# Attention value product: both halves of the split probabilities in one matmul, with the half-width row buffers regrouped into pairs

A Trainium2 kernel in Tile, reviewed for correctness before it was run.

## The reference

~~~python
import jax, jax.numpy as jnp
from jax import lax
import numpy as np
D_MODEL = 1024
BATCH = 1
SEQ = 1024
DEPTH = 2
A_HEADS = 4
A_KEY_DIM = 128
A_VAL_DIM = 128
A_KEY_WIDTH = A_HEADS * A_KEY_DIM
A_WIDTH = A_HEADS * A_VAL_DIM
HGRN_CHUNK = 64
B_WIDTH = D_MODEL - A_WIDTH
B_BLOCKS = 8
B_BLOCK_DIM = B_WIDTH // B_BLOCKS
B_CONV = 4
RG_C = 8.0
C_HEADS = 16
C_HEAD_DIM = D_MODEL // C_HEADS
Q_BLOCK = 128
D_FF = 2816
FFN_CONV = 3
EPS = 1e-6
N_EVEN = (DEPTH + 1) // 2
N_ODD = DEPTH // 2
EVEN_SIZES = (A_KEY_WIDTH, A_KEY_WIDTH, A_WIDTH, A_WIDTH, B_WIDTH, B_WIDTH)
EVEN_IN = sum(EVEN_SIZES)
ODD_SIZES = (D_MODEL, D_MODEL, D_MODEL, C_HEADS)
ODD_IN = sum(ODD_SIZES)
kernel_name = 'hybrid_hgrn2_rglru_fox_convffn'
def rms_norm(x, gain):
    xf = x.astype(jnp.float32)
    y = xf * lax.rsqrt(jnp.mean(xf * xf, axis=-1, keepdims=True) + EPS)
    return (y * gain.astype(jnp.float32)).astype(x.dtype)
def split_cols(t, sizes):
    return jnp.split(t, list(np.cumsum(sizes)[:-1]), axis=-1)
def causal_dwconv(x, w, b):
    K, C = w.shape
    y = lax.conv_general_dilated(x, w[:, None, :].astype(x.dtype), window_strides=(1,),
                                 padding=[(K - 1, 0)], dimension_numbers=('NWC', 'WIO', 'NWC'),
                                 feature_group_count=C)
    return y + b.astype(x.dtype)
def hgrn2_mix(q, f_logit, v, g, lb, norm_gain):
    Bsz, T, _ = q.shape
    N = T // HGRN_CHUNK
    def heads(t, d):
        return t.reshape(Bsz, N, HGRN_CHUNK, A_HEADS, d).transpose(0, 3, 1, 2, 4)
    forget = lb + (1.0 - lb) * jax.nn.sigmoid(f_logit.astype(jnp.float32))
    qh = heads(jax.nn.silu(q.astype(jnp.float32)), A_KEY_DIM)
    kh = heads(1.0 - forget, A_KEY_DIM)
    bcum = jnp.cumsum(heads(jnp.log(forget), A_KEY_DIM), axis=3)
    vh = heads(v.astype(jnp.float32), A_VAL_DIM)
    b_last = bcum[:, :, :, -1:]
    q_dec = qh * jnp.exp(bcum)
    scores = jnp.einsum('bhnck,bhnsk->bhncs', q_dec, kh * jnp.exp(-bcum))
    causal = jnp.tril(jnp.ones((HGRN_CHUNK, HGRN_CHUNK), dtype=bool))
    scores = jnp.where(causal, scores, 0.0)
    o_intra = jnp.einsum('bhncs,bhnsv->bhncv', scores, vh)
    chunk_upd = jnp.einsum('bhnck,bhncv->bhnkv', kh * jnp.exp(b_last - bcum), vh)
    chunk_dec = jnp.exp(b_last[:, :, :, 0])
    def step(S, inp):
        dec, upd = inp
        return dec[..., None] * S + upd, S
    S0 = jnp.zeros((Bsz, A_HEADS, A_KEY_DIM, A_VAL_DIM), jnp.float32)
    _, S_prev = lax.scan(step, S0, (jnp.moveaxis(chunk_dec, 2, 0), jnp.moveaxis(chunk_upd, 2, 0)))
    S_prev = jnp.moveaxis(S_prev, 0, 2)
    o = o_intra + jnp.einsum('bhnck,bhnkv->bhncv', q_dec, S_prev)
    o = o.transpose(0, 2, 3, 1, 4).reshape(Bsz, T, A_HEADS, A_VAL_DIM)
    o = o * lax.rsqrt(jnp.mean(o * o, axis=-1, keepdims=True) + EPS)
    o = o * norm_gain.astype(jnp.float32).reshape(A_HEADS, A_VAL_DIM)
    return o.reshape(Bsz, T, A_WIDTH) * jax.nn.sigmoid(g.astype(jnp.float32))
def block_diag(x, w, b):
    xb = x.reshape(x.shape[0], x.shape[1], B_BLOCKS, B_BLOCK_DIM)
    return jnp.einsum('btni,nij->btnj', xb, w.astype(jnp.float32)).reshape(x.shape) + b.astype(jnp.float32)
def rglru_mix(x_br, y_br, conv_w, conv_b, wa, ba, wx, bx, lam):
    xf = causal_dwconv(x_br, conv_w, conv_b).astype(jnp.float32)
    r = jax.nn.sigmoid(block_diag(xf, wa, ba))
    i = jax.nn.sigmoid(block_diag(xf, wx, bx))
    log_a = -RG_C * r * jax.nn.softplus(-lam.astype(jnp.float32))
    a = jnp.exp(log_a)
    u = jnp.sqrt(-jnp.expm1(2.0 * log_a)) * (i * xf)
    def combine(left, right):
        a1, b1 = left
        a2, b2 = right
        return a1 * a2, a2 * b1 + b2
    _, h = lax.associative_scan(combine, (a, u), axis=1)
    return h * jax.nn.gelu(y_br.astype(jnp.float32))
def fox_attention(q, k, v, f_logit):
    Bsz, T, _ = q.shape
    def heads(t):
        return t.astype(jnp.float32).reshape(Bsz, T, C_HEADS, C_HEAD_DIM).transpose(0, 2, 1, 3)
    qh = heads(q) * (C_HEAD_DIM ** -0.5)
    kh, vh = heads(k), heads(v)
    c = jnp.cumsum(jax.nn.log_sigmoid(f_logit.astype(jnp.float32)), axis=1).transpose(0, 2, 1)
    outs = []
    for blk in range(T // Q_BLOCK):
        s0 = blk * Q_BLOCK
        end = s0 + Q_BLOCK
        logits = jnp.einsum('bhqd,bhkd->bhqk', qh[:, :, s0:end], kh[:, :, :end])
        logits = logits + c[:, :, s0:end, None] - c[:, :, None, :end]
        mask = (s0 + jnp.arange(Q_BLOCK))[:, None] >= jnp.arange(end)[None, :]
        p = jax.nn.softmax(jnp.where(mask, logits, -jnp.inf), axis=-1)
        outs.append(jnp.einsum('bhqk,bhkd->bhqd', p, vh[:, :, :end]))
    o = jnp.concatenate(outs, axis=2)
    return o.transpose(0, 2, 1, 3).reshape(Bsz, T, D_MODEL)
def conv_ffn(x, w_up, conv_w, conv_b, w_down):
    hid = causal_dwconv(x @ w_up, conv_w, conv_b)
    gate, val = jnp.split(hid, 2, axis=-1)
    return (jax.nn.gelu(gate) * val) @ w_down
def setup_inputs(seed: int = 0) -> dict:
    key = jax.random.key(seed)
    ks = jax.random.split(key, 20)
    f32 = jnp.float32
    nrm = jax.random.normal
    a0 = jax.random.uniform(ks[11], (N_EVEN, B_WIDTH), f32, 0.9 ** (1.0 / RG_C), 0.999 ** (1.0 / RG_C))
    return {
        'x': nrm(ks[0], (BATCH, SEQ, D_MODEL), f32),
        'norm_gains': 1.0 + 0.1 * nrm(ks[1], (DEPTH, 4, D_MODEL), f32),
        'even_w_in': nrm(ks[2], (N_EVEN, D_MODEL, EVEN_IN), f32) * D_MODEL ** -0.5,
        'hgrn_lb_logits': 0.1 * nrm(ks[3], (DEPTH + 1, A_KEY_WIDTH), f32),
        'hgrn_norm': 1.0 + 0.1 * nrm(ks[4], (N_EVEN, A_WIDTH), f32),
        'rg_conv_w': nrm(ks[5], (N_EVEN, B_CONV, B_WIDTH), f32) * B_CONV ** -0.5,
        'rg_conv_b': 0.01 * nrm(ks[6], (N_EVEN, B_WIDTH), f32),
        'rg_wa': nrm(ks[7], (N_EVEN, B_BLOCKS, B_BLOCK_DIM, B_BLOCK_DIM), f32) * B_BLOCK_DIM ** -0.5,
        'rg_ba': 0.01 * nrm(ks[8], (N_EVEN, B_WIDTH), f32),
        'rg_wx': nrm(ks[9], (N_EVEN, B_BLOCKS, B_BLOCK_DIM, B_BLOCK_DIM), f32) * B_BLOCK_DIM ** -0.5,
        'rg_bx': 0.01 * nrm(ks[10], (N_EVEN, B_WIDTH), f32),
        'rg_lambda': jnp.log(a0) - jnp.log1p(-a0),
        'even_w_out': nrm(ks[12], (N_EVEN, A_WIDTH + B_WIDTH, D_MODEL), f32) * (A_WIDTH + B_WIDTH) ** -0.5,
        'odd_w_in': nrm(ks[13], (N_ODD, D_MODEL, ODD_IN), f32) * D_MODEL ** -0.5,
        'fox_f_bias': jax.random.uniform(ks[14], (N_ODD, C_HEADS), f32, 1.0, 5.0),
        'odd_w_out': nrm(ks[15], (N_ODD, D_MODEL, D_MODEL), f32) * D_MODEL ** -0.5,
        'ffn_w_up': nrm(ks[16], (DEPTH, D_MODEL, 2 * D_FF), f32) * D_MODEL ** -0.5,
        'ffn_conv_w': nrm(ks[17], (DEPTH, FFN_CONV, 2 * D_FF), f32) * FFN_CONV ** -0.5,
        'ffn_conv_b': 0.01 * nrm(ks[18], (DEPTH, 2 * D_FF), f32),
        'ffn_w_down': nrm(ks[19], (DEPTH, D_FF, D_MODEL), f32) * D_FF ** -0.5,
    }
def reference(x, norm_gains, even_w_in, hgrn_lb_logits, hgrn_norm, rg_conv_w, rg_conv_b, rg_wa, rg_ba,
              rg_wx, rg_bx, rg_lambda, even_w_out, odd_w_in, fox_f_bias, odd_w_out,
              ffn_w_up, ffn_conv_w, ffn_conv_b, ffn_w_down):
    lb_all = jnp.cumsum(jax.nn.softmax(hgrn_lb_logits.astype(jnp.float32), axis=0), axis=0)
    for l in range(DEPTH):
        g = norm_gains[l]
        h = rms_norm(x, g[0])
        if l % 2 == 0:
            e = l // 2
            qa, fa, ia, ga, xb, yb = split_cols(h @ even_w_in[e], EVEN_SIZES)
            oa = hgrn2_mix(qa, fa, ia, ga, lb_all[l], hgrn_norm[e])
            ob = rglru_mix(xb, yb, rg_conv_w[e], rg_conv_b[e], rg_wa[e], rg_ba[e], rg_wx[e], rg_bx[e], rg_lambda[e])
            mix = jnp.concatenate([oa, ob], axis=-1).astype(h.dtype) @ even_w_out[e]
        else:
            o = l // 2
            qc, kc, vc, fc = split_cols(h @ odd_w_in[o], ODD_SIZES)
            mix = fox_attention(qc, kc, vc, fc + fox_f_bias[o]).astype(h.dtype) @ odd_w_out[o]
        x = x + rms_norm(mix, g[1])
        h = rms_norm(x, g[2])
        x = x + rms_norm(conv_ffn(h, ffn_w_up[l], ffn_conv_w[l], ffn_conv_b[l], ffn_w_down[l]), g[3])
    return x
_drawn_inputs = setup_inputs
def setup_inputs(seed=0):
    import zlib
    import numpy as np
    out = dict(_drawn_inputs(seed))
    spreads = {}
    factors = {'hgrn_lb_logits': 8.0, 'rg_ba': 34.946, 'rg_bx': 25.755, 'ffn_conv_b': 4.76}
    for name, (base, spread) in spreads.items():
        noise = np.random.default_rng([zlib.crc32(name.encode()), seed]).standard_normal(out[name].shape)
        drawn = base * np.exp(spread * noise) if base else spread * noise
        out[name] = __import__('jax').numpy.asarray(drawn.astype(out[name].dtype))
    for name, factor in factors.items():
        out[name] = (out[name] * factor).astype(out[name].dtype)
    return out
~~~

## The kernel before

This version passed the check below.

Parts that the change does not touch are left out, as marked.

~~~python
from contextlib import ExitStack
import concourse.bass as bass
import concourse.tile as tile
from concourse import mybir
from concourse.masks import make_identity
from concourse._compat import with_exitstack
F32 = mybir.dt.float32
F32R = mybir.dt.float32r
I32 = mybir.dt.int32
BF16 = mybir.dt.bfloat16
U8 = mybir.dt.uint8
AF = mybir.ActivationFunctionType
ALU = mybir.AluOpType
AX = mybir.AxisListType
PSUM = bass.MemoryType.PSUM
DRAM = bass.MemoryType.DRAM
P = 128
D = 1024
T = 1024
KT = D // P
HT = 512
NH = T // HT
DFF = 2816
FT = DFF // P
EPS = 1e-6
NEG = -3.0e38
NSLOT = 23
NHALF = 11
KEY_STEPS, SCORE_STEPS, GATE_STEPS, MIX_STEPS, OUT_STEPS = 26, 8, 14, 20, 20
NORM_STEPS, DOWN_NORM_STEPS, TURN_STEPS = ((36, 46), (36, 30)), (36, 56), 2
AHEAD = 6
HF = FT // 2
PASSES = ((0, 1), (2, 3)), ((0, 1), (2,), (3,))
# ... lines 34 to 54 left out
):
    nc = tc.nc
    act, dve, pe, pool = nc.scalar, nc.vector, nc.tensor, nc.gpsimd
    const = ctx.enter_context(tc.tile_pool(name="const", bufs=1))
    dram = ctx.enter_context(tc.tile_pool(name="dram", bufs=1, space=DRAM))
    small = ctx.enter_context(tc.tile_pool(name="small", bufs=3))
    psp = ctx.enter_context(tc.tile_pool(name="psp", bufs=2, space=PSUM))
    rawp = ctx.enter_context(tc.tile_pool(name="rawp", bufs=3))
    wp = ctx.enter_context(tc.tile_pool(name="wp", bufs=4))
    hpool = ctx.enter_context(tc.tile_pool(name="hpool", bufs=4))
    low = [False]
    pools = {}
    stage = [None]
    def open_stage(**bufs):
        if stage[0] is not None:
            stage[0].close()
        stage[0] = ExitStack()
        pools.clear()
        for name, n in bufs.items():
            pools[name] = stage[0].enter_context(tc.tile_pool(name=name, bufs=n, reuse_waits="tile"))
    def open_rows():
        open_stage(s4=NSLOT, s2=NHALF)
    open_rows()
    def slot(name, shape=(P, D), dt=F32):
        return pools["s4"].tile(list(shape), dt, tag="s4", name=name)
    def half_slot(name, shape=(P, HT), dt=F32):
        return pools["s2"].tile(list(shape), dt, tag="s2", name=name)
    def bank(name):
        return psp.tile([P, HT], F32, tag="b4", name=name, bufs=4)
    def pj():
        return psp.tile([P, HT], F32, tag="pj", name="pj")
    def tr():
        return psp.tile([P, 4, P], F32, tag="tr", name="tr")
    x_rows = [x[0, t * P : (t + 1) * P, :] for t in range(8)]
    out_rows = [out[0, t * P : (t + 1) * P, :] for t in range(8)]
    mids = [
        [dram.tile([P, D], F32, tag=f"mid{i}_{t}", name=f"mid{i}_{t}") for t in range(8)]
        for i in range(3)
    ]
    hidden = [
        {
            nm: [dram.tile([P, n, HT] if n > 1 else [P, HT], F32, tag=f"{nm}_{l}_{f}", name=f"{nm}_{l}_{f}") for f in range(HF)]
            for nm, n in (("a11", 1), ("a2", 2), ("s21", 2), ("s3", 1), ("s4", 1))
        }
        for l in range(2)
    ]
    started = [dram.tile([P, 2, HT], F32, tag=f"started{f}", name=f"started{f}") for f in range(AHEAD)]
    ident = const.tile([P, P], F32, name="ident")
    make_identity(nc, ident)
# ... lines 104 to 106 left out
    def run_later(force=False):
        for it in later:
            it[0] -= 1
        while later:
            due = [it for it in later if force or it[0] <= 0]
            if not due:
                break
            for it in due:
                later.remove(it)
                it[1]()
    def rsqrt(v, n, tagp):
        y = small.tile([P, n], F32, tag=f"ry{n}", name=f"ry_{tagp}")
        c = small.tile([P, n], F32, tag=f"rc{n}", name=f"rc_{tagp}")
# ... lines 120 to 137 left out
    def load_split(src, a, alloc=None):
        b = HT // a
        raw = rawp.tile([P, a, b], F32, tag="raw", name="raw")
        nc.sync.dma_start(out=raw, in_=src)
        if alloc is None:
            hl = wp.tile([P, 2, a, b], F32R, tag="hl", name="hl")
# ... lines 144 to 147 left out
        return hl
    def split(hi, lo, src):
        act.copy(hi, src)
        dve.tensor_tensor(out=lo, in0=src, in1=hi.bitcast(F32), op=ALU.subtract)
    def mm3(o, wh, wl, xh, xl, start, stop, taps=False):
        pe.matmul(o, wh, xh, start=start, stop=False, skip_group_check=taps)
        pe.matmul(o, wh, xl, start=False, stop=False, skip_group_check=taps)
        pe.matmul(o, wl, xh, start=False, stop=stop, skip_group_check=taps)
    def load_cols(w, alloc=None):
        return [load_split(w[i].rearrange("p (k c) -> p k c", k=4), 4, alloc) for i in range(2)]
# ... lines 158 to 166 left out
    def new_half(i):
        return tuple(hpool.tile([P, KT, HT], F32R, tag="hT", name=f"h{s}{i}") for s in "hl")
    def new_h():
        return [new_half(i) for i in range(NH)]
    def rows_cols():
        return [hpool.tile([P, KT, HT], F32, tag="hT", name=f"hb{i}") for i in range(NH)]
    def gain_bcast(l, i):
        gs = []
        for n in range(2):
            g = half_slot(f"gain{l}{i}")
            nc.gpsimd.dma_start(out=g, in_=gains[l, i, n * HT : (n + 1) * HT].partition_broadcast(P))
            gs.append(g)
        return gs
    def root(a, b):
        nv, y, c = (small.tile([P, 1], F32, tag=f"r{t}", name=f"r{t}") for t in "vyc")
# ... lines 182 to 191 left out
    def moments(n, parts):
        if n == 1:
            return root(*parts)
        ss = small.tile([P, n], F32, tag=f"m{n}", name="ss")
# ... lines 196 to 202 left out
    def norm_rows(xts, g, spare=None):
        n = len(xts)
        ss = small.tile([P, n], F32, tag=f"ss{n}", name="ss")
        hts = []
        for i in range(n):
            ht = spare[i] if spare else slot("ht")
            act.activation(out=ht, in_=xts[i], func=AF.Square, accum_out=ss[:, i : i + 1])
            hts.append(ht)
# ... lines 211 to 219 left out
    def turns(ts, hts, h, new=None):
        new = new or tr
        def turn(t, ht, q):
            c0 = (t % 4) * P
            tp = new()
            for k in range(4):
                pe.transpose(tp[:, k, :], ht[:, (4 * q + k) * P : (4 * q + k + 1) * P], ident)
            if not isinstance(h[t // 4], tuple):
                act.copy(h[t // 4][:, 4 * q : 4 * q + 4, c0 : c0 + P], tp)
                return
            hh, hl = h[t // 4]
            split(hh[:, 4 * q : 4 * q + 4, c0 : c0 + P], hl[:, 4 * q : 4 * q + 4, c0 : c0 + P], tp)
        return [lambda t=t, ht=ht, q=q: turn(t, ht, q) for t, ht in zip(ts, hts) for q in range(2)]
    def turn_later(ts, hts, h, n, new=None, gap=TURN_STEPS):
# ... lines 234 to 236 left out
        hts = norm_rows(xts, g)
        turn_later(ts, hts, h, NORM_STEPS[ts[0] // 4][ts[0] // 2 % 2], gap=1 if ts[0] == 6 else TURN_STEPS)
    def tok_proj(half, tiles, wsrc, xsrc, gpost, dst, tail, early, passes=((0, 1, 2, 3),), beside=None, part=None, kept={}, primed=None):
        nk = len(tiles)
        ss0 = small.tile([P, 4], F32, tag="ss0", name="ss0")
        ss1 = small.tile([P, 4], F32, tag="ss1", name="ss1")
        def product(nh, acc, ks):
            for k in ks:
                w = kept[k] if nh and k in kept else load_split(wsrc(k, nh), 1)
                if beside and nh == 0:
                    beside(k)
                at = tiles[k]
                for tt, o in acc.items():
                    ah = at[:, 0, tt * P : (tt + 1) * P]
                    al = at[:, 1, tt * P : (tt + 1) * P]
                    mm3(o, ah, al, w[:, 0, 0], w[:, 1, 0], k == ks[0], k == ks[-1])
                    run_later()
        acc = {tt: bank("dn") for tt in range(4)}
        product(0, acc, range(nk))
        y0, y1 = {}, {}
        for tt in range(4):
            y0[tt] = half_slot("y0")
            act.activation(out=y0[tt], in_=acc[tt], func=AF.Square, accum_out=ss0[:, tt : tt + 1])
            dve.tensor_tensor(out=y0[tt], in0=acc[tt], in1=gpost[0], op=ALU.mult)
        def squares(tts):
            for tt in tts:
                y1[tt] = slot("y1")
                if part:
                    dve.tensor_tensor(out=y1[tt][:, :HT], in0=acc[tt], in1=part[tt], op=ALU.add)
                    acc[tt] = y1[tt][:, :HT]
                junk = half_slot("junk") if len(tts) == 1 else y1[tt][:, HT:]
                act.activation(out=junk, in_=acc[tt], func=AF.Square, accum_out=ss1[:, tt : tt + 1])
        def gains(tts):
            for tt in tts:
                dve.tensor_tensor(out=y1[tt][:, HT:], in0=acc[tt], in1=gpost[1], op=ALU.mult)
        def load_res(tt):
            xt = slot("xt")
            nc.sync.dma_start(out=xt, in_=xsrc[4 * half + tt])
            return xt
        res, rest = {}, []
        for ps in passes:
            if part:
                acc = dict(enumerate([pj(), pj()] + [tr().rearrange("p a b -> p (a b)") for _ in range(2)]))
                product(1, acc, [nk - 1])
            else:
                acc = {tt: bank("dn") for tt in ps}
                product(1, acc, sorted(range(nk), key=lambda k: (k + 0.5 if k < len(kept) else (k - len(kept) + 0.7) * nk / (nk - len(kept)))))
            if early:
                squares(ps)
                if primed and ps == passes[-1]:
                    primed()
                if primed:
                    res = {tt: load_res(tt) for tt in ps}
                gains(ps)
            for n in range(0, len(ps), 2):
                tts = ps[n : n + 2]
                xts, spare = [], []
                last = len(tts) == 1
                if not early:
                    squares(tts)
                if last:
                    gains(tts)
                cols = slice(tts[0], tts[-1] + 1)
                rs = moments(len(tts), [ss0[:, cols], ss1[:, cols]])
                if not early and not last:
                    gains(tts)
                for i, tt in enumerate(tts):
                    xt = res.pop(tt) if tt in res else load_res(tt)
                    y, r = y1[tt], rs[:, i : i + 1]
                    for cs, src in ((slice(0, HT), y0[tt]), (slice(HT, D), y[:, HT:])):
                        dve.scalar_tensor_tensor(
                            out=y[:, cs], in0=src, scalar=r, in1=xt[:, cs], op0=ALU.mult, op1=ALU.add
# ... lines 309 to 322 left out
    def combined(raws, begun, busy=pool):
        a11, a12, a21, a22 = raws
        def split_of(src, eng):
            w = wp.tile([P, 2, 4, P], F32R, tag="hl", name="hl")
# ... lines 327 to 329 left out
        def mixed(eng, a, b, op):
            t = pools["ws"].tile([P, 4, P], F32, tag="ws", name="ws")
# ... lines 332 to 334 left out
        if begun:
            s2 = mixed(dve, s1, a11, ALU.subtract)
            yield split_of(s2, dve)
            yield split_of(s1, dve)
            yield split_of(mixed(busy, a11, a21, ALU.subtract), dve)
            yield split_of(mixed(dve, a12, s2, ALU.subtract), dve)
            yield split_of(a22, dve)
            return
        yield split_of(a11, pool)
        yield split_of(s1, dve)
        s2 = mixed(dve, s1, a11, ALU.subtract)
        yield split_of(s2, dve)
        yield split_of(mixed(dve, a12, s2, ALU.subtract), dve)
        yield split_of(mixed(pool, a11, a21, ALU.subtract), dve)
        yield split_of(a12, pool)
        yield split_of(a22, dve)
    def up(l, hb, load_first, begin_down):
        cw = cws[l]
        def operand(own):
            shape = [P, 2, 4, HT]
            if own:
                return pools["ops"].tile(shape, F32R, tag="ops", name="op")
            return hpool.tile(shape, F32R, tag="hT", name="op")
# ... lines 358 to 360 left out
        def raw(f, s, i, own=None):
            own = "uraw" in pools and (s == 0 or own)
            name = "uraw" if own else "raw"
            t = (pools["uraw"] if own else rawp).tile([P, 4, P], F32, tag=name, name=name)
            nc.sync.dma_start(out=t, in_=w_up[l, s * FT + f, i].rearrange("p (k c) -> p k c", k=4))
            return t
        def tap(name="tap"):
            return pools["tap"].tile([P, HT], F32, tag="tap", name=name)
        def room(name):
            tag = "cc" if name == "c" else "cy"
            return pools[tag].tile([P, T], F32, tag=tag, name=name)
        def product(o, a, b, start):
            for k in range(4):
                mm3(o, a[:, 0, k], a[:, 1, k], b[:, 0, k], b[:, 1, k], start and k == 0, k == 3, True)
                run_later()
        def conv(s, f, c):
            ch = s * FT + f
            y = room("y")
            act.activation(out=y, in_=c, func=AF.Identity, scale=cw[:, 2, ch : ch + 1], bias=cw[:, 3, ch : ch + 1])
            for d in (1, 2):
# ... lines 381 to 391 left out
        for n in range(0, AHEAD, 2):
            ws = [[], []]
            for i in range(2):
                for e, f in enumerate(order[n : n + 2]):
                    a = raw(f, 0, i)
                    w = wp.tile([P, 2, 4, P], F32R, tag="hl", name="hl")
# ... lines 398 to 422 left out
        room2 = pools["ops"].tile([P, 2, 4, HT], F32, tag="ops", name="m")
# ... lines 424 to 475 left out
        for n, f in enumerate(order):
# ... lines 477 to 487 left out
            def ahead():
                nxt.append(next(more))
            c2 = room("c")
            if n < 2:
                y, z, u2, q, c1 = begun[n]
            else:
                y, z, u2, q = pj(), bank("z"), tap("u2"), tap("q")
            def second():
                o = y
# ... lines 497 to 523 left out
            else:
                c1, x, w3 = room("c"), bank("x"), None
                product(y, next(take), b11, True)
                act.copy(x, y)
# ... lines 528 to 547 left out
            act.copy(c2[:, first[0]], y)
            if n == 0 or n + 1 >= AHEAD:
                ahead()
            vl = conv(1, f, c2)
            dve.tensor_tensor(out=gt, in0=gt, in1=vl, op=ALU.mult)
            sums(n, g0, gt, c1)
            g0, ws, early = gt, more, nxt
        open_rows()
    def down(l, xsrc, dst, tail, primed):
        d = hidden[l]
        lo, hi = slice(0, HT), slice(HT, D)
        last = l == 1
        passes = PASSES[last]
        held, tens, kept, t2 = [None] * 4, {}, {}, {}
        made, st = [], {}
        def hold(b):
            held[b] = [hpool.tile([P, 8, HT], F32, tag="hT", name="wd"), None]
        def rest_of(b):
            held[b][1] = slot("we", (P, 2, HT))
            if b // 2 not in tens:
                tens[b // 2] = slot("wf", (P, 2, HT))
        def block(b, k):
            if k < 8:
# ... lines 571 to 579 left out
        def make_t2(k):
            t2[k] = half_slot("t2")
            less(t2[k], b22(k), b11(k))
        def make_t4(k):
            dve.tensor_tensor(out=b21(k), in0=b21(k), in1=b11(k), op=ALU.add)
        products = [
            (lambda k: d["a11"][k], b11, None),
            (lambda k: d["a2"][k][:, 0], b21, lambda k: less(b11(k), b12(k), b11(k))),
            (lambda k: d["s21"][k][:, 0], lambda k: t2[k], make_t2),
            (lambda k: d["s21"][k][:, 1], b11, lambda k: less(b21(k), b21(k), b22(k))),
            (lambda k: d["s4"][k], b22, lambda k: less(b12(k), b22(k), b12(k))),
            (lambda k: d["s3"][k], b12, make_t4),
        ]
        steps = [(n, k, range(4)) for n in range(6) for k in range(HF)]
        steps += [(6 + p, k, tts) for p, tts in enumerate(passes) for k in range(HF)]
        raws = {}
        def fetch(i):
            n, k, tts = steps[i]
            cs = slice(tts[0] * P, (tts[-1] + 1) * P)
            src = products[n][0](k) if n < 6 else d["a2"][k][:, 1, cs]
            if i < 4:
                r = pools["uraw"].tile([P, 4, P], F32, tag="uraw", name="ar").rearrange("p a b -> p (a b)")
            elif i % 2 or i < 8:
                r = rawp.tile([P, HT], F32, tag="raw", name="ar")
            else:
                r = half_slot("ar")
            r = r[:, : cs.stop - cs.start]
            nc.sync.dma_start(out=r, in_=src)
            raws[i] = r
        def keep(k):
            if k < 4 or last:
                if k % 4 == 0:
                    st["keep"] = hpool.tile([P, 4, 2, HT], F32R, tag="hT", name="kept")
                return st["keep"][:, k % 4]
            return slot("kept", (P, 2, HT), F32R) if k < 8 else None
        def make():
            i = len(made)
            if i == len(steps):
                return
            n, k, tts = steps[i]
            if i >= 4:
                for _ in range(2):
                    if rows:
                        b, kk = rows.pop(0)
                        if held[b] is None:
                            hold(b)
                        if kk >= 8 and held[b][1] is None:
                            rest_of(b)
                        load_row(b, kk)
                while st["fetched"] < min(i + 6, len(steps)):
                    fetch(st["fetched"])
                    st["fetched"] += 1
            if n < 6 and products[n][2]:
                products[n][2](k)
            r = raws.pop(i)
            a = st["ring"][:, i % 4] if i < 8 else st["al"][i % 4]
            w_ = r.shape[-1]
            split(a[:, 0, :w_], a[:, 1, :w_], r)
            if n > 6 and k in kept:
                w = kept[k]
            else:
                w = keep(k) if n == 6 else None
                if w is not None:
                    kept[k] = w
                else:
                    w = wp.tile([P, 2, HT], F32R, tag="hl", name="hl")
                src = products[n][1](k) if n < 6 else b21(k)
                split(w[:, 0], w[:, 1], src)
            made.append((a, w))
        def early():
            st["ring"] = hpool.tile([P, 4, 2, HT], F32R, tag="hT", name="ring")
            for i in range(7):
                fetch(i)
            st["fetched"] = 7
            hold(1)
            for k in range(8):
# ... lines 656 to 663 left out
        def run():
            gpost = gain_bcast(l, 3)
            ys = [slot("y") for _ in range(8)]
            st["al"] = [slot("al", (P, 2, HT), F32R) for _ in range(4)]
            sums = [[small.tile([P, 4], F32, tag=f"sq{h}{n}", name=f"sq{h}{n}", bufs=1) for n in range(2)] for h in range(2)]
            done = [0]
            def product(accs, start):
                n, _, tts = steps[done[0]]
                for k in range(HF):
# ... lines 673 to 676 left out
                    for j, i in enumerate(tts):
                        cs = slice(j * P, (j + 1) * P)
                        mm3(accs[i], a[:, 0, cs], a[:, 1, cs], w[:, 0], w[:, 1], start and k == 0, k == HF - 1, True)
                        run_later()
            def square(h, n, i, src):
                act.activation(out=half_slot("junk"), in_=src, func=AF.Square, accum_out=sums[h][n][:, i : i + 1])
            def add(i, cs, o):
                dve.tensor_tensor(out=ys[i][:, cs], in0=o, in1=ys[i][:, cs], op=ALU.add)
            ya = [pj(), pj()] + [tr().rearrange("p a b -> p (a b)") for _ in range(2)]
            product(ya, True)
            for i in range(4):
                act.copy(ys[i][:, lo], ya[i])
            x = [bank("x") for _ in range(4)]
            product(x, True)
            for i in range(4):
# ... lines 692 to 694 left out
            for i in range(4):
                act.copy(ys[i][:, hi], ya[i])
            z = [bank("z") for _ in range(4)]
            product(z, True)
            for i in range(4):
# ... lines 700 to 704 left out
            def finish(h, tts):
# ... lines 706 to 708 left out
                for i, tt in enumerate(tts):
                    xt = slot("xt")
                    nc.sync.dma_start(out=xt, in_=xsrc[4 * h + tt])
                    y, r = ys[4 * h + tt], rs[:, i : i + 1]
# ... lines 713 to 728 left out
            rest = []
            for ps in passes:
                product(ya, False)
                for i in ps:
                    act.copy(ys[4 + i][:, lo], ya[i])
                    square(1, 0, i, ya[i])
                if primed and ps == passes[-1]:
                    primed()
                rest.append(finish(1, ps))
            for fn in rest:
                if fn:
# ... lines 740 to 745 left out
    fgc = const.tile([P, 3, 4], F32, name="fgc")
    hvec = const.tile([P, 16], F32, name="hvec")
    vec = const.tile([P, 48], F32, name="vec")
    gcol = const.tile([P, KT], F32, name="gcol")
    sph = const.tile([P, 4], F32, name="sph")
    spn = const.tile([P, 4], F32, name="spn")
    cws = [const.tile([P, 4, 2 * FT], F32, name=f"cw{l}") for l in range(2)]
    ones = const.tile([P, P], F32, name="ones")
    fb = const.tile([16, 1], F32, name="fb")
    rh = const.tile([P, 4, 3], F32, name="rh")
    mask = const.tile([P, 4, P], U8, name="mask")
    cmask = const.tile([P, P], U8, name="cmask")
    negs = const.tile([P, P], F32, name="negs")
# ... lines 759 to 761 left out
    def mixer_vectors():
        lbv = vec[:, 0:12].rearrange("p (r h) -> p r h", r=3)
        mx = small.tile([P, 4], F32, tag="mx", name="mx", bufs=1)
        dve.tensor_tensor(out=mx, in0=lbv[:, 0], in1=lbv[:, 1], op=ALU.max)
        dve.tensor_tensor(out=mx, in0=mx, in1=lbv[:, 2], op=ALU.max)
        ex = small.tile([P, 3, 4], F32, tag="ex", name="ex", bufs=1)
# ... lines 768 to 778 left out
    def decay_vectors():
        lam = vec[:, 44:48]
        e = small.tile([P, 4], F32, tag="se", name="se", bufs=1)
        a1 = small.tile([P, 4], F32, tag="sa", name="sa", bufs=1)
        a2 = small.tile([P, 4], F32, tag="sb", name="sb", bufs=1)
# ... lines 784 to 811 left out
    def hgrn_blocks(hd):
# ... lines 813 to 890 left out
        def combine(half, states):
# ... lines 892 to 906 left out
            ss = small.tile([P, 4], F32, tag="ss4", name="ss4")
# ... lines 908 to 927 left out
    def rg_x(c):
        cc = slice(c, c + 1)
        bdw = const.tile([P, 2, P], F32, tag="bdw", name="bdw")
# ... lines 931 to 1002 left out
    def root_squares(half, acc):
# ... lines 1004 to 1006 left out
        ss = small.tile([P, 4], F32, tag="rx", name="rx")
# ... lines 1008 to 1073 left out
    od = [[dram.tile([P, HT], F32, tag=f"od{j}_{i}", name=f"od{j}_{i}") for i in range(NH)] for j in range(8)]
    qa = dram.tile([16, 4, T], F32, tag="qa", name="qa")
    ka = dram.tile([16, 4, T], F32, tag="ka", name="ka")
    zd = dram.tile([16, T], F32, tag="zd", name="zd")
    gs = {}
    def gate_setup():
# ... lines 1080 to 1085 left out
        wr = rawp.tile([P, KT, 16], F32, tag="raw", name="wfr")
# ... lines 1087 to 1114 left out
    def gate_sums():
# ... lines 1116 to 1118 left out
        act.activation(out=e, in_=e, func=AF.Exp)
        log1p_into(ls, e, s1, s2)
        dve.tensor_scalar(out=z, in0=z, scalar1=0.0, scalar2=None, op0=ALU.min)
        dve.scalar_tensor_tensor(out=ls, in0=ls, scalar=-2.0, in1=z, op0=ALU.mult, op1=ALU.add)
        dve.tensor_tensor_scan(s1, ones, ls, 0.0, ALU.mult, ALU.add)
    def gate_rows():
        s1, pfx, c, crs = gs["seg"][2], gs["seg"][6], gs["seg"][7], gs["crs"]
        off = pj()
        pe.matmul(off[:, 0:2], pfx, s1[:, P - 2 : P], start=True, stop=True)
        offs = small.tile([P, 1], F32, tag="offs", name="offs", bufs=1)
        dve.tensor_copy(offs, off[:, 1:2])
        for n, (sign, dst, r0) in enumerate(((1.0, qa, 2), (-1.0, ka, 0))):
            dve.tensor_scalar(out=c, in0=s1, scalar1=offs, scalar2=sign, op0=ALU.add, op1=ALU.mult)
            split(crs[:, 2 * n], crs[:, 2 * n + 1], c)
            for i in range(2):
                nc.sync.dma_start(
# ... lines 1135 to 1144 left out
    def qkv_slots(par, nm):
        if (par, nm) not in bufs:
            if nm == "v":
                bufs[par, nm] = [slot("v", (P, 8, P), F32R) for _ in range(2)]
            else:
                bufs[par, nm] = [[slot(f"{nm}{n}", (P, T), F32R) for _ in range(2)] for n in range(2)]
        return bufs[par, nm]
    MINE = [slice(0, 64), slice(64, 128)]
    def evac_q(j, half, o):
        cs = slice(half * HT, (half + 1) * HT)
        q1, q2 = proj[j]["q"]
        for i in range(2):
            mine, oth = MINE[i], MINE[1 - i]
            act.mul(q1[i][mine, cs], o[mine, :], 0.125)
            nc.sync.dma_start(out=q1[i][oth, cs].bitcast(F32), in_=q1[i][mine, cs].bitcast(F32))
            dve.scalar_tensor_tensor(
                out=q2[i][0:64, cs], in0=o[mine, :], scalar=0.125,
                in1=q1[i][mine, cs].bitcast(F32), op0=ALU.mult, op1=ALU.subtract,
            )
    def evac_k(j, half, o):
        cs = slice(half * HT, (half + 1) * HT)
        k1, k2 = proj[j]["k"]
        for i in range(2):
            mine, oth = MINE[i], MINE[1 - i]
            act.copy(k1[i][mine, cs], o[mine, :])
            nc.sync.dma_start(out=k2[i][0:64, cs].bitcast(F32), in_=k1[i][mine, cs].bitcast(F32))
            dve.tensor_tensor(
                out=k1[i][oth, cs], in0=o[mine, :], in1=k1[i][mine, cs].bitcast(F32), op=ALU.subtract
            )
    def evac_v(j, half, o):
        vT = half_slot("vT")
        act.copy(vT, o)
        vs = proj[j]["v"]
        def finish():
            t = tr() if j == 7 else pj().rearrange("p (a b) -> p a b", b=P)
            for i in range(4):
                pe.transpose(t[:, i, :], vT[:, i * P : (i + 1) * P], ident)
            kb = slice(4 * half, 4 * half + 4)
            for i in range(2):
                mine, oth = MINE[i], MINE[1 - i]
                split(vs[i][:, kb, mine], vs[i][:, kb, oth], t[:, :, mine])
            if half:
                proj[j]["ready"] = True
        after(4, finish)
    EVAC = {"q": evac_q, "k": evac_k, "v": evac_v}
    COL = {"q": 0, "k": 8, "v": 16}
    def project(j, order):
        pr = proj[j] = {"ready": False, "scores": False}
        ws = {}
        def fetch(nm):
            alloc = None
            if j == 0 and nm == "v":
                alloc = lambda shape: slot("w0", shape, F32R)
            ws[nm] = load_cols(w_qkv[COL[nm] + j], alloc)
            pr[nm] = qkv_slots(j % 2, nm)
# ... lines 1200 to 1203 left out
        for nm, half in order:
            if nm not in ws:
                fetch(nm)
            o = bank("pr") if j == 0 and nm == "q" else pj()
            for _ in proj_steps(o, ws[nm], h3, half):
                run_later()
                yield
            EVAC[nm](j, half, o)
            if nm == "k" and half:
                pr["scores"] = True
                if j:
# ... lines 1215 to 1219 left out
    GORD = [(0, 0), (1, 3), (0, 1), (1, 2), (1, 1), (0, 2), (1, 0), (0, 3)]
    GLAST = [(0, 0), (1, 1), (1, 0), (0, 1), (1, 3), (0, 2), (1, 2), (0, 3)]
    LOOK, LOOKLAST = 3, 6
    def attention():
        groups = [(j, i, g4) for j in range(8) for i, g4 in (GORD if j < 7 else GLAST)]
        units, pieces = [], []
        for gi, (j, i, g4) in enumerate(groups):
            first = len(units)
            units += [(gi, u) for u in range(g4 + 1)]
            for b in (2 * g4, 2 * g4 + 1):
                for c0 in range(0, (b + 1) * P, HT):
                    pieces.append([first - (LOOK if j < 7 else LOOKLAST), gi, b, c0])
        nxt, cnt = 10**9, 0
        for pc in reversed(pieces):
            st_ = min(pc[0], nxt)
            if st_ == nxt and cnt == 2:
                st_ -= 1
            cnt = cnt + 1 if st_ == nxt else 1
            nxt = pc[0] = st_
        prs = [{} for _ in groups]
        outs = {}
        pend = []
        def score(gi, b, c0):
            j, i, g4 = groups[gi]
            q1, q2 = (proj[j]["q"][n][i] for n in range(2))
            k1, k2 = (proj[j]["k"][n][i] for n in range(2))
            nk = (b + 1) * P
            qs = slice(b * P, nk)
            st = prs[gi].setdefault(b, {"lgs": []})
            if c0 == 0:
                st["nm"] = small.tile([P, 2], F32, tag="nm", name="nm", bufs=6)
                st["sm"] = small.tile([P, 2], F32, tag="sm", name="sm", bufs=6)
                st["p"] = slot("pl") if b >= 4 else half_slot("ps")
            nm, sm, p = st["nm"], st["sm"], st["p"]
            n = min(HT, nk - c0)
            cs = slice(c0, c0 + n)
            lg = bank("lg")
            pe.matmul(lg[:, :n], q1[:, qs], k1[:, cs], start=True, stop=False)
            pe.matmul(lg[:, :n], q2[0:68, qs], k2[0:68, cs], start=False, stop=True)
            if c0 + n == nk:
                dve.copy_predicated(lg[:, n - P : n], cmask, negs)
            x0 = c0 // HT
            dve.tensor_reduce(
                out=nm[:, x0 : x0 + 1], in_=lg[:, :n], axis=AX.X, op=ALU.max, negate=True
            )
            lgs = st["lgs"]
            lgs.append((lg, n, cs))
            if c0 + n < nk:
                return
            if len(lgs) == 2:
                dve.tensor_tensor(out=nm[:, 0:1], in0=nm[:, 0:1], in1=nm[:, 1:2], op=ALU.min)
            for x0, (lg, n, cs) in enumerate(lgs):
                act.activation(
                    out=p[:, cs], in_=lg[:, :n], func=AF.Exp, bias=nm[:, 0:1], accum_out=sm[:, x0 : x0 + 1]
                )
            if len(lgs) == 2:
                dve.tensor_tensor(out=sm[:, 0:1], in0=sm[:, 0:1], in1=sm[:, 1:2], op=ALU.add)
            dve.reciprocal(out=sm[:, 0:1], in_=sm[:, 0:1])
            dve.tensor_scalar(out=p[:, :nk], in0=p[:, :nk], scalar1=sm[:, 0:1], scalar2=None, op0=ALU.mult)
        def turn_unit(gi, u):
            j, i, g4 = groups[gi]
            pr = [prs[gi][2 * g4 + e2]["p"] for e2 in range(2)]
            last = u == g4
            t = tr().rearrange("p a b -> p (a b)")
            kb = 2 * u
            for e2 in range(2):
                pe.transpose(t[:, e2 * P : e2 * P + P], pr[e2][:, kb * P : kb * P + P], ident)
            n = 256
            for e2 in ((1,) if last else (0, 1)):
                pe.transpose(t[:, n : n + P], pr[e2][:, kb * P + P : kb * P + 2 * P], ident)
                n += P
            pt = [half_slot("pt", (P, HT), F32R) for _ in range(2)]
            split(pt[0][:, :n], pt[1][:, :n], t[:, :n])
            return gi, u, pt, n
        def weigh_unit(gi, u, pt, n):
            j, i, g4 = groups[gi]
            v = proj[j]["v"][i]
            mine, oth = MINE[i], MINE[1 - i]
            last = u == g4
            kb = 2 * u
            if u == 0:
                outs[gi] = bank("o")[:, :256]
            o = outs[gi]
            for s in range(2):
                pe.matmul(
                    o, v[:, kb, :], pt[s][:, 0:256], start=(u == 0 and s == 0), stop=False,
                    skip_group_check=True,
                )
            oc = o[:, 128:256] if last else o
            for s in range(2):
                pe.matmul(
                    oc, v[:, kb + 1, :], pt[s][:, 256:n], start=False, stop=(last and s == 1),
                    skip_group_check=True,
                )
            if last:
                ot = half_slot("ot", (P, 256))
                act.copy(ot[mine, :], o[oth, :])
                dve.tensor_tensor(out=ot[mine, :], in0=o[mine, :], in1=ot[mine, :], op=ALU.add)
                c0 = 256 * (g4 % 2)
                nc.sync.dma_start(out=od[j][g4 // 2][mine, c0 : c0 + 256], in_=ot[mine, :])
        at = 0
        for n in range(len(units) + 1):
            while at < len(pieces) and pieces[at][0] <= n:
                _, gi, b, c0 = pieces[at]
                at += 1
                yield groups[gi][0], "s", n
                score(gi, b, c0)
            if n < len(units):
                yield groups[units[n][0]][0], "t", n
                pend.append(turn_unit(*units[n]))
            if len(pend) == 2 or n == len(units):
                yield groups[pend[0][0]][0], "w", n
                weigh_unit(*pend.pop(0))
    ms = [[None] * 8 for _ in range(NH)]
    part = []
    EARLY = 2
    def load_mix(half, j):
        m = ms[half][j] = slot("m1", (P, 2, HT), F32R)
        oj = rawp.tile([P, HT], F32, tag="raw", name="oj")
        nc.sync.dma_start(out=oj, in_=od[j][half])
# ... lines 1340 to 1343 left out
    def early_out():
# ... lines 1345 to 1353 left out
        for n, (t0, k) in enumerate(turns):
# ... lines 1355 to 1363 left out
            if k == 6:
                y = slot("part", (P, 2, HT))
                for i in range(2):
                    act.copy(y[:, i], acc[i])
# ... lines 1368 to 1384 left out
    def tail_attention(ts, xts, spare):
        if not g3:
            g3.extend(gain_bcast(1, 0))
        hts = norm_rows(xts, g3, spare)
        if ts[0] < 4:
            turn_later(
                ts, hts, h3, DOWN_NORM_STEPS[ts[0] // 2], lambda: bank("tp").rearrange("p (a b) -> p a b", b=P), 1
            )
            return None
# ... lines 1394 to 1419 left out
    for j, kind, n in attention():
# ... lines 1421 to 1425 left out
        while credit >= 1.0:
            credit -= 1.0
            more()
        if kind == 't' and first_turn:
            first_turn = False
            more(6)
        while j not in proj or not proj[j]["ready" if kind == "w" else "scores"]:
            if not more():
                break
    while more():
# ... lines 1436 to 1451 left out
_INS = [
# ... lines 1453 to 1455 left out
_OUTS = [((1, 1024, 1024), "float32")]
# ... lines 1457 to 1494 left out
def kernel(**inputs):
# ... lines 1496 to 1503 left out
    for name in _INS:
        a = _np.ascontiguousarray(laid[name])
        arrays[f"in_{name}_dram"] = a
        args.append(nc.dram_tensor(f"in_{name}_dram", a.shape, _mybir.dt.from_np(a.dtype), kind="ExternalInput").ap())
    for i, (shape, dtype) in enumerate(_OUTS):
        dt = _mybir.dt.from_np(_np.dtype(dtype))
        args.append(nc.dram_tensor(f"out_{i}_dram", shape, dt, kind="ExternalOutput").ap())
# ... lines 1511 to 1516 left out
~~~

## The change

The value product of the attention used two matmuls per key block, one for the high and one for the low half of the split probabilities. The new code keeps both halves in one `[P, 2, HT]` tile and streams them through a single 512-column matmul into the two halves of one PSUM bank, then adds the useful parts at the end, leaving out the negligible low-by-low term. To make room, four of the eleven half-width slots become two pair slots in a pool `pt`, which also serve the `ar` loads of the down projection and the `y0` rows of the output projection. Probability rows of query blocks 0 and 1 now share one half slot.

~~~diff
--- before.py
+++ after.py
@@ -72,14 +72,22 @@
         pools.clear()
         for name, n in bufs.items():
             pools[name] = stage[0].enter_context(tc.tile_pool(name=name, bufs=n, reuse_waits="tile"))
     def open_rows():
-        open_stage(s4=NSLOT, s2=NHALF)
-    open_rows()
+        open_stage(s4=NSLOT, s2=NHALF - 4, pt=2)
+    open_stage(s4=NSLOT, s2=NHALF)
+    pair = [None, 0]
     def slot(name, shape=(P, D), dt=F32):
         return pools["s4"].tile(list(shape), dt, tag="s4", name=name)
     def half_slot(name, shape=(P, HT), dt=F32):
         return pools["s2"].tile(list(shape), dt, tag="s2", name=name)
+    def pair_slot(name, dt=F32):
+        if "pt" not in pools:
+            return half_slot(name, dt=dt)
+        if pair[0] is not pools["pt"] or pair[1] == 2:
+            pair[:] = pools["pt"], 0, pools["pt"].tile([P, 2, HT], dt, tag="pt", name=name)
+        pair[1] += 1
+        return pair[2][:, pair[1] - 1]
     def bank(name):
         return psp.tile([P, HT], F32, tag="b4", name=name, bufs=4)
     def pj():
         return psp.tile([P, HT], F32, tag="pj", name="pj")
@@ -254,9 +262,9 @@
         acc = {tt: bank("dn") for tt in range(4)}
         product(0, acc, range(nk))
         y0, y1 = {}, {}
         for tt in range(4):
-            y0[tt] = half_slot("y0")
+            y0[tt] = pair_slot("y0")
             act.activation(out=y0[tt], in_=acc[tt], func=AF.Square, accum_out=ss0[:, tt : tt + 1])
             dve.tensor_tensor(out=y0[tt], in0=acc[tt], in1=gpost[0], op=ALU.mult)
         def squares(tts):
             for tt in tts:
@@ -601,9 +609,9 @@
                 r = pools["uraw"].tile([P, 4, P], F32, tag="uraw", name="ar").rearrange("p a b -> p (a b)")
             elif i % 2 or i < 8:
                 r = rawp.tile([P, HT], F32, tag="raw", name="ar")
             else:
-                r = half_slot("ar")
+                r = pair_slot("ar")
             r = r[:, : cs.stop - cs.start]
             nc.sync.dma_start(out=r, in_=src)
             raws[i] = r
         def keep(k):
@@ -1248,9 +1256,12 @@
             st = prs[gi].setdefault(b, {"lgs": []})
             if c0 == 0:
                 st["nm"] = small.tile([P, 2], F32, tag="nm", name="nm", bufs=6)
                 st["sm"] = small.tile([P, 2], F32, tag="sm", name="sm", bufs=6)
-                st["p"] = slot("pl") if b >= 4 else half_slot("ps")
+                if b == 1:
+                    st["p"] = prs[gi][0]["room"][:, P : 3 * P]
+                else:
+                    st["room"] = st["p"] = slot("pl") if b >= 4 else half_slot("ps")
             nm, sm, p = st["nm"], st["sm"], st["p"]
             n = min(HT, nk - c0)
             cs = slice(c0, c0 + n)
             lg = bank("lg")
@@ -1287,35 +1298,28 @@
             n = 256
             for e2 in ((1,) if last else (0, 1)):
                 pe.transpose(t[:, n : n + P], pr[e2][:, kb * P + P : kb * P + 2 * P], ident)
                 n += P
-            pt = [half_slot("pt", (P, HT), F32R) for _ in range(2)]
-            split(pt[0][:, :n], pt[1][:, :n], t[:, :n])
+            pt = pools["pt"].tile([P, 2, HT], F32R, tag="pt", name="pt")
+            split(pt[:, 0, :n], pt[:, 1, :n], t[:, :n])
             return gi, u, pt, n
         def weigh_unit(gi, u, pt, n):
             j, i, g4 = groups[gi]
             v = proj[j]["v"][i]
             mine, oth = MINE[i], MINE[1 - i]
             last = u == g4
             kb = 2 * u
             if u == 0:
-                outs[gi] = bank("o")[:, :256]
+                outs[gi] = bank("o").rearrange("p (s c) -> p s c", s=2)
             o = outs[gi]
-            for s in range(2):
-                pe.matmul(
-                    o, v[:, kb, :], pt[s][:, 0:256], start=(u == 0 and s == 0), stop=False,
-                    skip_group_check=True,
-                )
-            oc = o[:, 128:256] if last else o
-            for s in range(2):
-                pe.matmul(
-                    oc, v[:, kb + 1, :], pt[s][:, 256:n], start=False, stop=(last and s == 1),
-                    skip_group_check=True,
-                )
+            pe.matmul(o, v[:, kb, :], pt[:, :, 0:256], start=(u == 0), stop=False, skip_group_check=True)
+            oc = o[:, :, 128:256] if last else o
+            pe.matmul(oc, v[:, kb + 1, :], pt[:, :, 256:n], start=False, stop=last, skip_group_check=True)
             if last:
                 ot = half_slot("ot", (P, 256))
-                act.copy(ot[mine, :], o[oth, :])
-                dve.tensor_tensor(out=ot[mine, :], in0=o[mine, :], in1=ot[mine, :], op=ALU.add)
+                act.copy(ot[mine, :], o[oth, 0])
+                for s in range(2):
+                    dve.tensor_tensor(out=ot[mine, :], in0=o[mine, s], in1=ot[mine, :], op=ALU.add)
                 c0 = 256 * (g4 % 2)
                 nc.sync.dma_start(out=od[j][g4 // 2][mine, c0 : c0 + 256], in_=ot[mine, :])
         at = 0
         for n in range(len(units) + 1):
~~~

## The check

The check is the build for the chip, then a run in the instruction-level simulator with its race detector on. The run must end, and the outputs must be finite and agree with the reference within bounds. The ways it can end:

A. it passes
B. a data race: two accesses to the same memory (SBUF, PSUM or DRAM) that nothing orders, a PSUM bank conflict among them
C. a semaphore race: a wait that different increments can meet, or an increment or clear that is not ordered with a wait and can change what the wait sees
D. deadlock or hang: instructions wait on each other for ever, whether the build finds the cycle, the simulator stops, or the run times out
E. NaN or inf turns up in an output or on the way
F. wrong values: finite, but they differ from the reference by more than the check allows
G. a read of memory that was never written or still holds another tile's data, or an access out of bounds
H. the build refuses the kernel: no space, an operand or instruction that the hardware rules do not allow, or a check of the builder such as low-precision accumulation
I. the chip stops the program with an error

## The review, before the run

**SBUF space.** `open_stage(s4=NSLOT, s2=NHALF - 4, pt=2)` takes 7 × 2 KiB + 2 × 4 KiB = 22 KiB, the same as 11 × 2 KiB. The first stage keeps `s2=NHALF` without `pt`, and `pair_slot` falls back to `half_slot` there.

**`pair_slot` state.** A stale half would be handed out if a user stopped after an odd number of calls.
- `down(0)` has 66 + 22 = 88 steps. Even `i` from 8 to 86 makes 40 calls.
- `down(1)` has 99 steps. Even `i` from 8 to 98 makes 46 calls.
- `tok_proj` makes 4 calls per half.
- All counts are even, so `pair[1] == 2` forces a fresh tile before `y0`, even though attention takes `pt` tiles directly in between.
- A reopened stage is caught by `pair[0] is not pools["pt"]`; the old pool object stays referenced.

**`pt` slots in `down`.** `make(i)` fetches up to step i+5 before it consumes step i.
- Pair (16, 18) is first written in `make(11)`.
- Pair (8, 10) has had its last split in `make(10)`, so two buffers suffice in code order.
- The same spacing repeats every four steps.

**`pt` slots in attention.** At `turn_unit(n)` only unit n-1 is still pending, because unit n-2 was weighed in iteration n-1. Two tiles suffice.

**`pt` slots for `y0`.** Four rows fill two tiles. All are read by `scalar_tensor_tensor` inside the same `tok_proj` call, before the next half writes.

**`s2` with seven slots.** The peak is at the last head pair, with `LOOKLAST = 6`.
- Units of j=7 start at 140. The pieces of (0,0), (1,1), (1,0) and (0,1) run at 134, 135, 137 and 138.
- The first of these rows is freed only by turn 140. Live `ps` tiles are now 1 + 2 + 1 + 2 = 6, leaving one slot for `vT`.
- The old code had 8 `ps` plus 2 tiles of the current `pt`, leaving one of 11, so the margin is unchanged.
- `ot` appears at iterations 136, 140, 141 and so on, when at most five `ps` are live.
- For j<7 the peak is 3 `ps` plus `ot` and `vT`.
- In `tok_proj`, `y0` used to take four of eleven, so the other users were already held to seven.
- In `down` the visible users are `gpost`, `g3`, `t2` and `junk`, about six.

The hidden gate setup is one place where a count cannot be closed.

**Shared row.** Block 0 writes columns 0:128. Block 1 gets `room[:, P : 3 * P]` and uses 256 columns, so the ranges are disjoint. `pieces` keeps b=0 before b=1 in the same `gi`, so `prs[gi][0]["room"]` exists. The transposes read 0:128 and the two blocks of the view, all written.

**PSUM bank `o`.**
- The first matmul has `start=(u == 0)` and writes all 2 × 256 = 512 fp32 columns, exactly one bank. Every column's written bit is set before anything accumulates.
- The Trainium skill's "PSUM — Partial Sum Buffer" says that a matmul without the first flag adds where the bit is set. The strided `o[:, :, 128:256]` therefore accumulates correctly.
- Shapes agree: `pt[:, :, 256:n]` is 2 × 128 for the last unit (n = 384) and 2 × 256 otherwise.
- The 512-column moving operand is within the limit, and the matmul stays inside one bank.

**Values.** Rows `mine` hold v_hi and rows `oth` hold v_lo. The result is `o[oth, 0] + o[mine, 0] + o[mine, 1]`, that is v_lo·p_hi + v_hi·p_hi + v_hi·p_lo. Only v_lo·p_lo is dropped, which `mm3` also omits everywhere.

**Ordering.** `split`, the matmuls, the ACT copy and the two in-place DVE adds all go through Tile tiles, so waits are generated. Each DVE add has one PSUM input and one SBUF input.

**Uninitialised reads.** The matmuls read only `[:n]` of each half, which `split` wrote.

Least trust goes to the seven `s2` slots: the peak is exactly full, and some users lie in parts not shown.

A 86%, B 1%, C 1%, D 6%, E 1%, F 1%, G 1%, H 3%, I 0%

Forecast: A

## The result

The version passed the check.

## An earlier try

An earlier version of this change deadlocked:

~~~text
DeadlockException: Deadlock detected!
Tile ps_14614 (needed by I-14620, InstActivation from kernel.py::1280) is waiting for a slot of tag 's2' of pool 's2' (bufs=5); all of that tag's slots are held by ps_14443, ps_14454, ps_14492, ps_14503, ps_14590.
Tile lg_14713 (needed by I-14714, InstMatmult from kernel.py::1265) is waiting for a slot of tag 'b4' of pool 'psp' (bufs=4); all of that tag's slots are held by lg_14615, lg_14662, lg_14676, o_14643.
Tile raw_14918 (needed by I-14919, InstDMACopy from kernel.py::149) is waiting for a slot of tag 'raw' (without tag= or offset=, a tile's tag is its name) of pool 'rawp' (bufs=3); all of that tag's slots are held by raw_14796, raw_14838, raw_14874.
Tile hl_14798 (needed by I-14799, InstTensorCopy from kernel.py::154) is waiting for a slot of tag 'hl' (without tag= or offset=, a tile's tag is its name) of pool 'wp' (bufs=4); all of that tag's slots are held by hl_14653, hl_14691, hl_14724, hl_14755.
If the tiles on a line above must be live at the same time, raise bufs= for their tag or give some of them another tag.
  line 1512, in kernel: with _tile.TileContext(nc) as tc:
~~~

From that version to this one:

~~~diff
--- before.py
+++ after.py
@@ -67,19 +67,19 @@
     stage = [None]
     def open_stage(**bufs):
         if stage[0] is not None:
             stage[0].close()
         stage[0] = ExitStack()
         pools.clear()
         for name, n in bufs.items():
             pools[name] = stage[0].enter_context(tc.tile_pool(name=name, bufs=n, reuse_waits="tile"))
     def open_rows():
-        open_stage(s4=NSLOT, s2=NHALF - 6, pt=3)
+        open_stage(s4=NSLOT, s2=NHALF - 4, pt=2)
     open_stage(s4=NSLOT, s2=NHALF)
     pair = [None, 0]
     def slot(name, shape=(P, D), dt=F32):
         return pools["s4"].tile(list(shape), dt, tag="s4", name=name)
     def half_slot(name, shape=(P, HT), dt=F32):
         return pools["s2"].tile(list(shape), dt, tag="s2", name=name)
     def pair_slot(name, dt=F32):
         if "pt" not in pools:
             return half_slot(name, dt=dt)
@@ -1251,19 +1251,22 @@
             j, i, g4 = groups[gi]
             q1, q2 = (proj[j]["q"][n][i] for n in range(2))
             k1, k2 = (proj[j]["k"][n][i] for n in range(2))
             nk = (b + 1) * P
             qs = slice(b * P, nk)
             st = prs[gi].setdefault(b, {"lgs": []})
             if c0 == 0:
                 st["nm"] = small.tile([P, 2], F32, tag="nm", name="nm", bufs=6)
                 st["sm"] = small.tile([P, 2], F32, tag="sm", name="sm", bufs=6)
-                st["p"] = slot("pl") if b >= 4 else half_slot("ps")
+                if b == 1:
+                    st["p"] = prs[gi][0]["room"][:, P : 3 * P]
+                else:
+                    st["room"] = st["p"] = slot("pl") if b >= 4 else half_slot("ps")
             nm, sm, p = st["nm"], st["sm"], st["p"]
             n = min(HT, nk - c0)
             cs = slice(c0, c0 + n)
             lg = bank("lg")
             pe.matmul(lg[:, :n], q1[:, qs], k1[:, cs], start=True, stop=False)
             pe.matmul(lg[:, :n], q2[0:68, qs], k2[0:68, cs], start=False, stop=True)
             if c0 + n == nk:
                 dve.copy_predicated(lg[:, n - P : n], cmask, negs)
             x0 = c0 // HT
~~~

## Which parts matter

Each of these was run through the same check:

- the change without its part at lines 1291 to 1317 (from `pt = [half_slot("pt", (P, HT), F32R) for _ in range(2)]`) of the kernel before: deadlocked ("DeadlockException: Deadlock detected! / Tile pt_15044 (needed by I-15046, InstTensorTensor from kernel.py::159) is waiting for a slot of tag 's2' of pool 's2' (bufs=7); all of that tag's slots are held by ps_14776, ps_14827, ps_14838, ps_14929, ps_15002, ps_15016, pt_15043. / Tile hl_15194 (needed by I-15195, InstTensorCopy from kernel.py::154) is waiting for a slot of tag 'hl' (without tag= or offset=, a tile's tag is its name) of pool 'wp' (bufs=4); all of that tag's slots are held by hl_15032, hl_15068, hl_15102, hl_15147.")

## Why

**The seven half-width slots decide it.** In code order the tight spot is the start of the last head pair.
- Units of j=7 begin at 140. With `LOOKLAST = 6`, the half-row pieces of the first four groups of `GLAST` are scored in iterations 134, 135, 137 and 138.
- Their first reader after `score` is `turn_unit` of unit 140, so all these rows are written before any is transposed.
- With `st["p"] = prs[gi][0]["room"][:, P : 3 * P]` they need 1 + 2 + 1 + 2 = 6 slots. Without it they need 8.

**The earlier try** had five slots and no shared row. Its waiter, `ps_14614`, is a probability row written in `score`. All five holders are also `ps` rows, with lower numbers, so they were placed first. A row is held until its transposes in `turn_unit`. With eight rows due before the first such transpose, five slots cannot do.

The second report line follows. `lg_14615` stands next to the waiting row in number and cannot be drained until the Exp has somewhere to write. An `o` bank ends in a copy to `ot`, also an `s2` tile. The `raw` and `hl` lines name further stalled loads and splits; the report does not say how they tie in.

**The run with the old `pt` lines** kept seven slots and the shared row. Its holders are six `ps` tiles and `pt_15043`. By their numbers the rows stand as one, two, one, two, which is the pattern of the four groups. In code order `pt_15043` and `pt_15044` follow those rows, the first took the last slot, and the second waits. So moving the split rows to `pools["pt"]` is necessary at this size, and six live rows is what that run shows held there. The passing version has one slot over.

**The two `pt` slots.** At `turn_unit(n)` only unit n-1 is pending, so two tiles are live. `pair_slot` callers finish even: 40 and 46 `ar` loads in the two `down` calls, and four `y0` rows per half. An odd count would have handed a later caller the second half of an old tile (not run).

**The shared row.** Block 0 uses columns 0:128 and block 1 columns 128:384. `pieces` keeps block 0 first, so `room` exists. A view starting at column 0 would have overwritten block 0's row before its transposes (not run).

**The PSUM bank.** `start=(u == 0)` goes with a matmul over all 2 × 256 = 512 columns, so every column is overwritten once and each later matmul of the group adds to the columns it names. The Trainium skill's page "PSUM — Partial Sum Buffer" says that the first-matmul flag clears the written bits of the whole bank on the quadrants that the matmul writes, here all four. A `start` on the second matmul, `o[:, :, 128:256]` or the whole of `o`, would therefore have lost sums (not run).

**The values.** `o[oth, 0]`, `o[mine, 0]` and `o[mine, 1]` are low × high, high × high and high × low. The one product left out, low × low, is also left out by `mm3`. The old code summed it into rows that were added in, so the results can differ slightly; both versions passed the check.

**Not settled.** The last step changed the slot split and the shared row together. Seven slots without sharing should fall one short of eight by the count, and five with sharing one short of six; neither was run. No run isolates `pair_slot` or the PSUM layout, and nothing shown gives the speed.

## On a chip

No chip run is shown. The skill's PSUM page says that the chip raises no error when one group clears another's written bits, but the code sets `start` once per bank and group, so that risk looks closed. How the chip rounds F32R operands, and whether one 512-column matmul is faster here than two of 256, rest on nothing shown.

## The review in hindsight

The forecast was right. The deciding step was the `s2` count: "Live `ps` tiles are now 1 + 2 + 1 + 2 = 6, leaving one slot". The run with the old `pt` lines shows exactly six `ps` rows held, grouped in that pattern.

One comparison holds only if the unit before has already been weighed. The review says that the old code had "8 `ps` plus 2 tiles of the current `pt`", so "the margin is unchanged". At `turn_unit(n)` the two tiles of unit n-1 are still in `pend`; the review used that very fact for the new pool a few lines earlier. In code order the old need at iteration 138 was 8 + 2 + 2 = 12 against 11 slots, so the old version passed only because a ready `weigh_unit` ran ahead of its place. The deadlock report agrees: no older `pt` pair is among its holders. The new version, with `pt` in its own pool, fits in code order at this spot, which the old one did not.

For `down`, "about six" is an estimate and not a count. Naming the seven `s2` slots as the place of least trust was sound.

## What to carry to other kernels

When tiles are moved between pools at equal bytes, recount each tag's live tiles at the deepest look-ahead, counting in code order every tile already written whose last reader is still to come. Include tiles of work that is queued but not yet done, here the `pend` unit. Where two uses of a slot can share it, check that their columns are disjoint and that the first is always written first. When several products are accumulated in one PSUM bank at the same time, as here, check that the first matmul issued there carries the first flag and writes every quadrant used, and that no other matmul carries it on those quadrants until these sums are finished.
